# A change to a kernel

A Trainium2 kernel in raw Bass. Each change is traced through the code before it is run; then its result is given, and at the end why.

## The inputs

From the reference program:

~~~python
D_MODEL = 1024
BATCH = 1
SEQ = 256
DEPTH = 1
MOBA_HEADS = 8
HEAD_DIM = 64
MOBA_WIDTH = MOBA_HEADS * HEAD_DIM
MOBA_BLOCK = 256
MOBA_TOPK = 3
MOBA_Q_CHUNK = 32
ROPE_THETA = 500000.0
ROPE_DIM = HEAD_DIM // 4
RWKV_HEADS = 8
RWKV_WIDTH = RWKV_HEADS * HEAD_DIM
RWKV_DECAY_LORA = 64
RWKV_AAA_LORA = 64
RWKV_GATE_LORA = 128
RWKV_SHIFT_WIDTH = 3 * RWKV_WIDTH + RWKV_DECAY_LORA + RWKV_AAA_LORA + RWKV_GATE_LORA
GN_EPS = 64e-5
IN_SIZES = (MOBA_WIDTH, MOBA_WIDTH, MOBA_WIDTH, RWKV_SHIFT_WIDTH, 2 * D_MODEL)
IN_WIDTH = sum(IN_SIZES)
PEER_HEADS = 8
PEER_NKEYS = 128
PEER_EXPERTS = PEER_NKEYS * PEER_NKEYS
PEER_QDIM = 256
PEER_HALF = PEER_QDIM // 2
PEER_TOPK = 16
PEER_CHUNK = 128
RMS_EPS = 1e-6
NEG_INF = -1e30
DEPTH_2 = 2
N_A = DEPTH_2 // 2
N_B = DEPTH_2 - N_A
H_A = 4
DK_A = D_MODEL // H_A
DV_A = 2 * DK_A
WIDTH_A = H_A * DV_A
CHUNK = 128
ROPE_BASE_A = 10000.0
H_B = 16
QK_NOPE = 128
QK_ROPE = 64
V_HEAD = 128
Q_LORA = 768
KV_LORA = 512
Q_BLOCK = 128
def setup_inputs(seed=0):
    out = dict(first_inputs(seed))
    for name, value in second_inputs(seed + 1).items():
        if name != "x":
            out[name + "_2"] = value
    return out
def setup_inputs(seed=0):
    import zlib
    import numpy as np
    out = dict(_drawn_inputs(seed))
    spreads = {}
    factors = {'b_ada': 3.608,
     'norm1_g': 5.059,
     'q_norm_g': 8.0,
     'k_norm_g': 8.0,
     'rwkv_w2': 6.539,
     'rwkv_k_k': 7.695,
     'rwkv_k_a': 4.041,
     'rwkv_ln_g': 8.0,
     'rwkv_ln_b': 32.715,
     'norm2_g': 3.908,
     'b_q_norm_2': 8.0,
     'kv_norm_2': 8.0}
    for name, (base, spread) in spreads.items():
        noise = np.random.default_rng([zlib.crc32(name.encode()), seed]).standard_normal(out[name].shape)
        drawn = base * np.exp(spread * noise) if base else spread * noise
        out[name] = __import__('jax').numpy.asarray(drawn.astype(out[name].dtype))
    for name, factor in factors.items():
        out[name] = (out[name] * factor).astype(out[name].dtype)
    return out
~~~

## The kernel

This version passes the check below. Parts that the changes do not touch are left out, as marked.

~~~python
import concourse.bass as bass
from concourse import mybir
from concourse.alu_op_type import AluOpType as ALU
from contextlib import ExitStack
import numpy as np
F32 = mybir.dt.float32
F32R = mybir.dt.float32r
I32 = mybir.dt.int32
U32 = mybir.dt.uint32
ACT = mybir.ActivationFunctionType
AX = mybir.AxisListType
P = 128
T = 256
# ... lines 14 to 47 left out
BASE = MANY * PIECE
PEER_BASE = FEW * PIECE
ARENA = 36200
# ... lines 51 to 65 left out
    for _ in range(4):
# ... lines 67 to 87 left out
CHUNKS = chunk_order()
LATER = CHUNKS.index(("a_qk", 0))
def chunk_size(c):
    kt, nf, _ = WEIGHTS[CHUNKS[c][0]]
# ... lines 92 to 101 left out
        elif c in mixed:
# ... lines 103 to 111 left out
def chunk_rounds():
    n, rounds = [0] * MANY, []
    for c in range(len(CHUNKS)):
# ... lines 115 to 122 left out
def dma_order():
    lo, hi = CHUNKS.index(("in_v", 0)), CHUNKS.index(("adr", 15)) + 1
    def free(c):
        return chunk_before(c) + (0.5 if CHUNKS[c][0] == "adr" else -1.5)
    return list(range(lo)) + sorted(range(lo, hi), key=free) + list(range(hi, len(CHUNKS)))
# ... lines 128 to 135 left out
        self.at, self.bank, self.zero, self.dry = {}, {}, zero, True
    def on(self, name):
        if self.dry:
            return self.at.get(name, (self.zero, 1))
        return self.at[name]
class Lane:
    def __init__(self, q, sem, marks):
        self.q, self.sem, self.marks, self.n, self.met = q, sem, marks, 0, {}
    def wait_ge(self, sem, v):
        if v > self.met.get(sem.name, 0):
            self.met[sem.name] = v
            self.q.wait_ge(sem, v)
    def up(self, name=None):
        self.n += 1
        if name is not None:
            self.mark(name)
        return self.sem, 1
    def mark(self, name):
        self.marks.at[name] = (self.sem, self.n)
    def last(self):
        return self.sem, self.n
class Arena:
    def __init__(self, t, lo, hi):
        self.t, self.at, self.hi = t, lo, hi
    def take(self, n):
        o = self.at
        self.at += n
        assert self.at <= self.hi, (self.at, self.hi)
        return self.t[:, o:o + n]
# ... lines 165 to 168 left out
def bc(ap, n):
    return ap.unsqueeze(1).broadcast_to([P, n, T])
# ... lines 171 to 176 left out
class Mem:
    def __init__(self, nc, ctx, D, out):
        def sbuf(name, shape, dt=F32):
            return ctx.enter_context(nc.sbuf_tensor(name, shape, dt))
        def sem(name):
            return ctx.enter_context(nc.semaphore(name))
        self.D, self.out = D, out
        self.ar, self.con, self.vec = sbuf("ar", [P, ARENA]), sbuf("con", [P, C1W]), sbuf("vec", [P, VECW])
# ... lines 185 to 187 left out
        self.RL = sbuf("RL", [P, 16 * T], F32R)[:, :].rearrange("p (k t) -> p k t", k=16)
        self.WH, self.WL = sbuf("WH", [P, NS * PIECE], F32R), sbuf("WL", [P, NS * PIECE], F32R)
        self.ps = [ctx.enter_context(nc.psum_tensor(f"ps{i}", [P, 512], F32)) for i in range(8)]
        self.pe_done, self.dve_done, self.act_done, self.pool_done = (
# ... lines 192 to 197 stand in the diff
        self.peer()
        self.layer_a()
        self.layer_b()
    def cst(self, name, lo=0, hi=None):
        o, w = C1[name]
        return self.con[:, o + lo:o + (w if hi is None else hi)]
    def vc(self, name, i=0, n=1):
        o, _ = VEC[name]
        return self.vec[:, o + i:o + i + n]
    def m4(self, name):
        return self.cst(name).unsqueeze(1).broadcast_to([P, 4, P])
    def tile(self, name):
        return self.ps[self.marks.bank.get(name, 0)][:, :]
    def chunk(self, c):
        s = chunk_slot(c)
        o = s * PIECE if c >= LATER or s < FEW else self.extra_at + (s - FEW) * PIECE
        return self.ar[:, o:o + chunk_size(c)]
    def loaded(self, c):
        return self.slot_loaded[chunk_slot(c)], 16 * ROUND[c]
    def front(self):
        ar = self.ar
        A = Arena(ar, FEW * PIECE, ARENA)
        self.cA, self.sA, self.tS = A.take(T), A.take(T), A.take(256).rearrange("p (q i) -> p q i", q=4)
        self.cwide = ar[:, A.at:A.at + 1024]
# ... lines 222 to 229 left out
        self.XN = ar[:, xn_at:xn_at + 2048].rearrange("p (k t) -> p k t", k=8)
        self.XM = ar[:, xn_at + 2048:xn_at + 4096].rearrange("p (k t) -> p k t", k=8)
# ... lines 232 to 238 left out
        R = Arena(ar, prep_at, A.at)
# ... lines 240 to 245 left out
        L = Arena(ar, lora_at, lora_at + 1536)
# ... lines 247 to 252 left out
        S = Arena(ar, places_at, A.at)
# ... lines 254 to 259 left out
        Q = Arena(ar, st_at, st_at + 2048)
# ... lines 261 to 263 left out
        self.sqH, self.rsH = ar[:, places_at:places_at + 2048].rearrange("p (k t) -> p k t", k=8), self.Ysq[:, 0, :]
        self.MIX = ar[:, prep_at:prep_at + 2048].rearrange("p (k t) -> p k t", k=8)
# ... lines 266 to 270 left out
    def peer(self):
        ar, RH, RL = self.ar, self.RH, self.RL
        third = 32 * T
        self.H = ar[:, PEER_BASE:PEER_BASE + 3 * third].rearrange("p (i t) -> p i t", t=T)
        at = PEER_BASE + 2 * third
        self.Qp = Arena(ar, at, ARENA).tiles(16)
        self.S = ar[:, at + 4096:at + 8192].rearrange("p (a g n) -> p a g n", a=2, g=16)
        M = Arena(ar, at, at + 4096)
        self.cand = M.take(2048).rearrange("p (h x) -> p h x", h=8)
        self.top = M.take(256).rearrange("p (g k) -> p g k", g=16)
        self.ti = M.take(256).bitcast(U32).rearrange("p (g k) -> p g k", g=16)
        self.tif = M.take(256).rearrange("p (h a k) -> p h a k", h=8, a=2)
        self.bs = M.take(128).rearrange("p (h k) -> p h k", h=8)
        self.bj = M.take(128).bitcast(U32).rearrange("p (h k) -> p h k", h=8)
        self.raw, self.fi = M.take(128).bitcast(U32), M.take(128)
# ... lines 286 to 294 stand in the diff
        B = Arena(self.ar, BASE, ARENA)
        K2B = B.take(512)
        self.keep = B.at
        K2 = B.take(2048)
        self.K2, self.K2B = K2, K2B
        self.cosA, self.sinA, self.dec = K2[:, 0:T], K2[:, T:2 * T], K2[:, 512:2048]
        self.cosB, self.sinB = K2B[:, 0:T], K2B[:, T:2 * T]
        self.QK = B.tiles(16)
        self.V2 = B.take(4096).rearrange("p (t f) -> p t f", t=2)
        self.Gs = B.tiles(16)
        self.tb = [B.tiles(4) for _ in range(2)]
        self.sgA = [B.tiles(2) for _ in range(2)]
        self.PT = [B.take(384) for _ in range(4)]
        self.meanA, self.rsdA = B.take(T), B.take(T)
        self.diag = [B.take(128) for _ in range(8)]
# ... lines 310 to 312 left out
    def layer_b(self):
        B = Arena(self.ar, self.keep, ARENA)
        self.kr, self.Kn = B.tiles(2), B.tiles(16)
        self.V3 = B.take(4096).rearrange("p (t f) -> p t f", t=2)
        self.Qr = B.tiles(8)
        at = B.at
        self.Qn = B.tiles(16)
        Bn = Arena(self.ar, at, B.at)
        self.lat, self.Ql, self.sq6 = Bn.tiles(4), Bn.tiles(6), Bn.tiles(6)
        self.rsdB, self.meanB = B.take(T), B.take(T)
        self.sr = B.tiles(2)
        self.sgB = [B.tiles(2) for _ in range(2)]
        self.att3 = [B.take(384) for _ in range(3)], [B.take(384) for _ in range(2)]
        self.GB = B.tiles(16)
        self.lnB = flat(self.V3)[:, 0:2048].rearrange("p (k t) -> p k t", k=8)
class Feed:
    def __init__(self, split):
        self.split, self.issued, self.taken, self.ni, self.nt = split, 0, 0, 0, 0
    def take(self):
        while self.issued < len(CHUNKS) and self.ni - self.nt < NS and self.issued - self.taken < FEW:
            name, j = CHUNKS[self.issued]
            if name not in RAW:
                if self.split is not None:
                    self.split(self.ni, name, j)
                self.ni += 1
            self.issued += 1
        n = self.nt
        if CHUNKS[self.taken][0] not in RAW:
            self.nt += 1
        self.taken += 1
        return n
def low_on_gpsimd(name, j):
    return name == "in_g" or name == "u" and j < 32 and j % 4 != 3
def split_views(m, n, name, j):
    kt, nf, _ = WEIGHTS[name]
    c = CHUNKS.index((name, j))
# ... lines 349 to 355 left out
        kt, nf, _ = WEIGHTS[SPLIT[x][0]]
# ... lines 357 to 362 left out
        for _ in range(2 * nf - 1):
# ... lines 364 to 372 left out
        for _ in range(3):
# ... lines 374 to 387 left out
    for _ in range(n):
        next(steps, None)
def finish(steps):
    for _ in steps:
        pass
def beside(main, side, ratio):
    due = 0.0
    for _ in main:
        due += ratio
        while due >= 1:
            due -= 1
            next(side, None)
def tensor_program(q, m):
    p = Lane(q, m.pe_done, m.marks)
    on, cst, small = m.marks.on, m.cst, m.small
    ident, ones, blk = cst("ident"), cst("ones"), cst("blk")
    RH, RL = m.RH, m.RL
# ... lines 405 to 411 left out
        m.marks.bank[name] = b
        return m.ps[b][:, :]
    def bank(name, of=ring):
        b = of["ids"][of["at"] % len(of["ids"])]
        of["at"] = (of["at"] + 1) % len(of["ids"])
        return give(b, name)
    def mm(o, pairs, start=True, stop=True, skip=False):
        for i, (l, r) in enumerate(pairs):
            ins = q.matmul(o, l, r, start=start and i == 0, stop=stop and i == len(pairs) - 1, skip_group_check=skip)
        return ins
# ... lines 422 to 426 left out
    def take():
        n = feed.take()
        name, j = SPLIT[n]
        _, _, h, l, halves = split_views(m, n, name, j)
        return n, h, l, halves
# ... lines 432 to 480 left out
    def colsum(tile, x, nk, need):
        p.wait_ge(*on(need))
        mm(bank(tile)[:, 0:T], [(ones, x[:, k, :]) for k in range(nk)]).then_inc(*p.up(tile))
    def tile_sums(tag, f, last, sq, x=None):
# ... lines 485 to 490 left out
        ins = mm(b[:, T:2 * T], [(ones, sq[:, f, :])], start=f == 0 and x is None, stop=f == last, skip=True)
        if f == last:
            ins.then_inc(*p.up((tag, "sums")))
    def blksum(tag, src, need):
        s2 = flat(src)
        for f in range(2):
            b = bank((tag, f))
            p.wait_ge(*on(need))
            mm(b, [(blk, s2[:, f * 512:(f + 1) * 512])]).then_inc(*p.up((tag, f)))
# ... lines 500 to 504 left out
    def spread(tag, rows, need):
# ... lines 506 to 508 left out
        for g in range(2):
            if g == 1:
                p.wait_ge(*p.last())
            for f, o in zip(range(0, 4, 2), banks):
                s = slice(32 * (f + g), 32 * (f + g) + 32)
                mm(o[:, g * w:(g + 1) * w], [(cst("spread")[s, :], rows[s, :])]).then_inc(*p.up((tag, f)))
    def ada(j):
# ... lines 516 to 520 left out
        p.wait_ge(*m.loaded(c))
# ... lines 522 to 531 left out
    def attention(tag, heads, dv, parts, vof, base, pts, scs, need):
        def scores(h):
# ... lines 534 to 538 left out
            mm(b[:, 128:384], [(x[:, 128:256], k[:, 0:256]) for x, k in pr]).then_inc(*p.up((tag, "sc", h)))
# ... lines 540 to 545 left out
        def values(h):
# ... lines 547 to 550 left out
            mm(b[o:o + dv, 128:256], [(vof(h, 1), pts[h % 2][:, 256:384])], start=False).then_inc(*p.up((tag, "va", h)))
# ... lines 552 to 655 left out
    def states():
        ST, U, WT = m.ST, m.U0, m.WT
        beT, kdT, vT = (m.turned[n] for n in ("be", "kd", "v"))
        for c in range(8):
# ... lines 660 to 681 left out
            if c < 7:
                p.wait_ge(*on(("out", ("ws", c, 1))))
                outer(bs, beT, lambda par, k, f: U[rb:rb + 32, hf, par, k, :], False).then_inc(*p.up(("state mm", c)))
            if c % 4 == 3:
# ... lines 686 to 688 left out
                for g in gs:
                    p.wait_ge(*on(("out", ("ar", g))))
# ... lines 691 to 714 left out
    def partners(f):
# ... lines 716 to 719 left out
        mm(b, [(cst("rotA"), m.qk[:, f:f + 2, :])]).then_inc(*p.up(("rotA", f)))
    def y_sum(tag, hf, src, need):
        b = bank((tag, hf))
        p.wait_ge(*on(need))
        mm(b4(b), [(blk, src[:, :, hf * P:(hf + 1) * P])]).then_inc(*p.up((tag, hf)))
# ... lines 725 to 727 left out
    def front():
# ... lines 729 to 733 left out
        mm(bank(("norm1",))[:, 0:T], [(ones, m.rs)]).then_inc(*p.up(("norm1",)))
# ... lines 735 to 767 left out
        ring["ids"], ring["at"] = [0, 1, 2, 3, 4, 7], 0
# ... lines 769 to 779 left out
        at = attention("moba", 8, 64, lambda h: [(head(m.qk[:, 0:4, :], h), head(m.qk[:, 4:8, :], h))],
                       lambda h, kt: m.Vt[:, kt, 64 * h:64 * h + 64], lambda h: 64 * (h % 2), m.att1[1], m.att1[0],
                       ["qk ready"])
        for i, _ in enumerate(states()):
# ... lines 784 to 801 left out
        ring["ids"], ring["at"] = list(range(7)), 0
# ... lines 803 to 825 left out
        for _ in range(16):
# ... lines 827 to 829 left out
    def up(b_):
        for r in range(16):
            n, h, l, halves = take()
            tile = ("up", b_, r)
            b = bank(tile)
            for i, (x, z) in enumerate(halves):
                p.wait_ge(*on(("lo", n, i)))
                for e in range(2):
                    fs = slice(e * P, (e + 1) * P)
                    ins = mm3(b[:, e * T:(e + 1) * T], [(h[:, k, fs], l[:, k, fs], RH[:, k, :], RL[:, k, :])
                                                        for k in range(x, z)], start=i == 0 and e == 0,
                              stop=i == 1 and e == 1, skip=True)
                    if e == 0:
                        yield
# ... lines 844 to 858 stand in the diff
        for r in range(16):
            n, h, l, _ = take()
            p.wait_ge(*on(("hidden lo", b_, r)))
            xh, xl = m.HG[r % 2]
            end = b_ == 3 and r == 15
            for e, tt in ((0, 0), (1, 0), (0, 1), (1, 1)) if end else ((0, 0), (0, 1), (1, 0), (1, 1)):
                p.wait_ge(*on(("lo", n, e)))
                ts = slice(tt * P, (tt + 1) * P)
                for dh in range(2):
                    ds = slice(dh * 512, dh * 512 + 512)
                    ins = mm3(acc[tt * 2 + dh], [(xh[:, e, ts], xl[:, e, ts], h[:, e, ds], l[:, e, ds])],
                              start=b_ == 1 and r == 0 and e == 0, stop=end and e == 1)
                ins.then_inc(*p.up(("down", b_, r)))
                if end and e == 1:
                    p.mark(("down tokens", tt))
                if tt == 1:
                    p.mark(("used", n, e))
                yield
    def peer():
        proj("wq", 0, by="xs2")
        feed.take()
        p.wait_ge(*m.loaded(CHUNKS.index(("sub", 0))))
        p.wait_ge(*on(("out", ("wq", 14))))
        sub = m.chunk(CHUNKS.index(("sub", 0)))
        for tt in range(2):
            for g in range(0, 16, 4):
                tile = ("keys", tt, g)
                b = bank(tile)
                for k in range(4):
                    ins = mm(b[:, k * P:(k + 1) * P], [(m.Qp[:, g + k, tt * P:(tt + 1) * P], sub[:, (g + k) * P:(g + k + 1) * P])])
                ins.then_inc(*p.up(tile))
        p.mark("sub used")
        ring["ids"], ring["at"] = [0, 1, 2, 3], 0
        finish(up(0))
        finish(up(1))
        for tt in range(2):
            b = bank(("ids", tt))
            p.wait_ge(*on("routed"))
            for i in range(3):
                ins = q.transpose(b[:, i * P:(i + 1) * P], m.res[tt][i], ident)
# ... lines 899 to 912 stand in the diff
            holder[4 + i] = ("down", i)
        banks = [bank(("turn back", k)) for k in range(0, 8, 2)]
        for tt in range(2):
            p.wait_ge(*on(("out", ("down", 2 * tt))))
            p.wait_ge(*on(("out", ("down", 2 * tt + 1))))
# ... lines 918 to 922 left out
        ring["ids"], ring["at"] = list(range(7)), 0
# ... lines 924 to 932 left out
    def retention():
        proj("a_qk", 0, by="xs3")
        steps = tok_steps("a_v", 0)
        for h in range(4):
# ... lines 937 to 940 left out
            mm(b[:, 0:256], [(k[:, d, 0:128], x[:, d, :]) for d in range(2)])
            mm(b[:, 256:384], [(k[:, d, 128:256], x[:, d, 128:256]) for d in range(2)]).then_inc(*p.up(("ret", h)))
        finish(steps)
        steps = proj_steps("a_g", 0)
        for j in range(8):
            some(steps, 4)
            if j < 4:
# ... lines 948 to 950 left out
                for tt in range(2):
                    b = bank(("ret o", j, tt))
                    mm(b, [(w[:, tt * P:(tt + 1) * P], m.V2[:, 0, c])] + [(w[:, 256:384], m.V2[:, 1, c])] * tt
                       ).then_inc(*p.up(("ret o", j, tt)))
            elif j >= 5:
                for h in (0, 1) if j == 5 else (j - 4,):
                    for f in range(0, 4, 2):
# ... lines 958 to 960 left out
                        for g in range(2):
                            for tt in range(2):
                                o = g * T + tt * P
                                ins = mm(b[:, o:o + P], [(m.oT[h][:, tt, (f + g) * P:(f + g + 1) * P], m.diag[2 * h + tt])])
# ... lines 965 to 968 left out
    def rotB(tag, x, need):
# ... lines 970 to 972 left out
        mm(b[:, 0:n * T], [(cst("rotB"), x)]).then_inc(*p.up((tag, "rot")))
# ... lines 974 to 997 left out
        for _ in attention("mla", 16, 128, parts, lambda h, kt: m.V3[:, kt, h * P:(h + 1) * P], lambda h: 0, m.att3[1],
                           m.att3[0], ["qr roped"]):
# ... lines 1000 to 1008 left out
def scalar_program(q, m):
    a = Lane(q, m.act_done, m.marks)
    on, cst, vc, small, tile = m.marks.on, m.cst, m.vc, m.small, m.tile
    RH, RL = m.RH, m.RL
    def AC(o, x, f, name=None, apart=False, **k):
        if not apart:
            a.wait_ge(*a.last())
        q.activation(o, x, f, **k).then_inc(*a.up(name))
    def hi(n, name, j):
        c, src, h, l, halves = split_views(m, n, name, j)
        a.wait_ge(*m.loaded(c))
        for i, (x, z) in enumerate(halves):
            if n >= NS:
                a.wait_ge(*on(("used", n - NS, half_over(n, i))))
            q.activation(h[:, x:z, :], src[:, x:z, :], ACT.Copy).then_inc(*a.up(("hi", n, i)))
# ... lines 1024 to 1026 left out
    def copies(dst):
        def each(t, f, n):
            a.wait_ge(*on(t))
            q.activation(dst[:, f:f + n, :], tile(t)[:, 0:n * T].rearrange("p (n t) -> p n t", n=n),
                         ACT.Copy).then_inc(*a.up(("out", t)))
        return each
    def token_copies(dst):
        def each(t, tt, f, n):
            a.wait_ge(*on(t))
            q.activation(dst[:, tt, f:f + n], tile(t)[:, 0:n], ACT.Copy).then_inc(*a.up(("out", t)))
        return each
    def split_act(tag, src, k0, *need):
# ... lines 1039 to 1041 left out
        for x in range(0, nk, 4):
            z = min(x + 4, nk)
            q.activation(RH[:, k0 + x:k0 + z, :], src[:, x:z, :], ACT.Copy).then_inc(*a.up((tag, "hi", x)))
# ... lines 1045 to 1052 left out
        AC(o, x, ACT.Sqrt, name, scale=1.0 / n, bias=cst("eps", eps, eps + 1))
# ... lines 1054 to 1057 left out
    def ada_rows(j):
# ... lines 1059 to 1061 left out
        q.activation(m.ada_rows[j % 2], tile(("ada", j))[:, 0:256], ACT.Copy).then_inc(*a.up(("out", ("ada", j))))
# ... lines 1063 to 1093 left out
    def front():
# ... lines 1095 to 1114 left out
        for _ in range(7):
# ... lines 1116 to 1194 left out
        at = attention("moba", 8, evac, m.att1[1], m.att1[0])
# ... lines 1196 to 1215 left out
        for x in range(0, 8, 4):
            some(steps, 8)
            a.wait_ge(*on(("mix", x + 2)))
            q.activation(RH[:, x:x + 4, :], m.MIX[:, x:x + 4, :], ACT.Copy).then_inc(*a.up(("mixs", "hi", x)))
# ... lines 1220 to 1232 left out
    def turned(nm):
        for h in range(2):
            t = ("turned", nm, h)
            a.wait_ge(*on(t))
            AC(m.turned[nm][:, h, :], tile(t), ACT.Copy, ("out", t))
    def beside_recurrence():
        yield from walk_tok("in_v", feed, token_copies(m.Vt))
        def queries(t, f, n):
# ... lines 1241 to 1244 left out
            q.activation(m.qk[:, f:f + n, :], b, ACT.Copy, scale=vc("kg" if i else "qg")).then_inc(*a.up(("out", t)))
        yield
        qk = walk("in_qk", feed, queries)
        for nm in ("v", "al", "be", "kd"):
            if nm == "v":
                a.wait_ge(*on("bonus ready"))
# ... lines 1251 to 1256 left out
        def half_tanh(t, f, n):
            a.wait_ge(*on(t))
            a.wait_ge(*on(("yk", 3) if f < 4 else ("ar", 3) if f < 8 else ("wt", 3)))
# ... lines 1260 to 1263 left out
        for _ in range(16):
# ... lines 1265 to 1267 left out
    def group(g):
# ... lines 1269 to 1271 left out
        def copy(o, t, b):
            a.wait_ge(*on(t))
            q.activation(o, b, ACT.Copy).then_inc(*a.up(("out", t)))
# ... lines 1275 to 1297 left out
    def up(b_):
        for r in range(16):
            feed.take()
            yield
            yield
            yield
            t = ("up", b_, r)
            a.wait_ge(*on(t))
            if b_ == 3:
                a.wait_ge(*on("ids ready"))
            elif b_ == 2:
                a.wait_ge(*on(("hidden lo", 1, r)))
            i0 = 32 * PLACE[b_] + 2 * r
            q.activation(m.H[:, i0:i0 + 2, :], tile(t).rearrange("p (n t) -> p n t", n=2),
                         ACT.Gelu).then_inc(*a.up(("out", t)))
            yield
    def down(b_, before=None):
        def pair(r):
            a.wait_ge(*on(("gated", b_ // 2, T - 8)))
            if r >= 2:
                a.wait_ge(*on(("down", b_, r - 2)))
            elif before is not None:
                a.wait_ge(*on(("down", before, 14 + r)))
            i0 = 32 * PLACE[b_] + 2 * r
            q.activation(m.HG[r % 2][0], m.H[:, i0:i0 + 2, :], ACT.Copy).then_inc(*a.up(("hidden hi", b_, r)))
        pair(0)
        for r in range(16):
            feed.take()
            if r < 15:
                pair(r + 1)
            yield
# ... lines 1329 to 1334 stand in the diff
                yield
            for _ in range(2):
                yield
            gf = m.res[tt][2].rearrange("p (h k) -> p h k", h=8)
            a.wait_ge(*on(("best", tt)))
            AC(gf, gf, ACT.Exp, ("best exp", tt))
# ... lines 1341 to 1345 left out
    def peer():
        proj("wq", copies(m.Qp))
        feed.take()
        for tt in range(2):
            for g in range(0, 16, 4):
                t = ("keys", tt, g)
                a.wait_ge(*on(t))
                AC(m.S[:, tt, g:g + 4, :], b4(tile(t)), ACT.Copy, ("out", t))
        r = routing()
# ... lines 1355 to 1361 stand in the diff
        finish(down(2, 0))
        finish(down(3, 2))
        for tt in range(2):
            a.wait_ge(*on(("down tokens", tt)))
            AC(m.ot[:, tt, 512:1024], m.ps[4 + tt * 2 + 1][:, :], ACT.Copy, ("out", ("down", tt * 2 + 1)))
        for k in range(0, 8, 2):
            a.wait_ge(*on(("x peer", k + 1)))
            q.activation(RH[:, k:k + 2, :], m.X[:, k:k + 2, :], ACT.Copy).then_inc(*a.up(("xs3", "hi", k)))
        barrier(2)
    def retention():
        proj("a_qk")
        def values(t, tt, f, n):
            a.wait_ge(*on(t))
            i = 4 * (f // 512) + 2 * (f // 256 % 2) + tt
            q.activation(m.V2[:, tt, f:f + n], tile(t)[:, 0:n], ACT.Copy,
# ... lines 1377 to 1384 left out
        def heads_out(h):
            o = (8 + 4 * h) % 16
            a.wait_ge(*on(("o retention", h)))
            q.activation(RH[:, o:o + 4, :], m.oA[:, 4 * h:4 * h + 4, :], ACT.Copy).then_inc(*a.up(("os", "hi", h)))
        steps = walk("a_g", feed, silu)
        for j in range(8):
            some(steps, 4)
            if j < 4:
                for tt in range(2):
# ... lines 1394 to 1396 left out
                    AC(m.tb[tt][:, 0:2, :], pairs(tile(t)), ACT.Square, ("o squared", j), accum_out=m.o_squares[:, i:i + 1])
                    q.activation(m.oT[j][:, tt, :], tile(t), ACT.Copy).then_inc(*a.up(("out", t)))
            if j == 3:
                a.wait_ge(*a.last())
# ... lines 1401 to 1413 left out
    def layer_norm(l, sq, mean, rsd):
        tag = ("ln", l)
        AC(small[:, 48:49], cst("eps", 0, 1), ACT.Sqrt)
        a.wait_ge(*on((tag, "sums")))
        AC(mean, m.ps[7][:, 0:T], ACT.Square, (tag, "mean squared"), scale=1.0 / 1024)
        root(rsd, (tag, "var"), rsd, 1, 2, (tag, "root"))
    def mla():
        def with_squares(dst, tag, at, *need):
            def each(t, f, n):
# ... lines 1423 to 1427 left out
                q.activation(dst[:, g:g + 2, :], b, ACT.Copy).then_inc(*a.up(("out", t)))
            return each
        def sum_root(tag, n):
            root(m.rsdB, (tag, "ms"), tile((tag, "ms"))[:, 0:T], n, 0, (tag, "root"))
            a.mark(("out", (tag, "ms")))
        def gate(t, f, n):
            i = f // 2
            a.wait_ge(*on(t))
            if i >= 2:
                a.wait_ge(*on(("out", ("b_g", f - 4))))
            q.activation(m.sgB[i % 2], pairs(tile(t)), ACT.Tanh, scale=0.5).then_inc(*a.up(("tanh b", f)))
# ... lines 1439 to 1454 left out
        def heads_out(i):
            o = (8 + 2 * i) % 16
            a.wait_ge(*on(("o gated", i)))
            q.activation(RH[:, o:o + 2, :], m.Qn[:, 2 * i:2 * i + 2, :], ACT.Copy).then_inc(*a.up(("os2", "hi", i)))
        at = attention("mla", 16, lambda h, b, name: AC(m.Qn[:, h, :], b[:, 0:256], ACT.Copy, name), m.att3[1], m.att3[0])
        for i, _ in enumerate(at):
# ... lines 1461 to 1476 left out
def vector_program(q, m):
    v = Lane(q, m.dve_done, m.marks)
    on, cst, vc, small, mod, tile = m.marks.on, m.cst, m.vc, m.small, m.mod, m.tile
    RH, RL = m.RH, m.RL
    def TT(o, x, y, op, name=None):
        v.wait_ge(*v.last())
        q.tensor_tensor(o, x, y, op).then_inc(*v.up(name))
    def TS(o, x, s1, s2, op0, op1, name=None):
        v.wait_ge(*v.last())
# ... lines 1486 to 1489 left out
    def STT(o, x, s, y, op0, op1, name=None):
        v.wait_ge(*v.last())
        q.scalar_tensor_tensor(o, x, s, y, op0, op1).then_inc(*v.up(name))
    def CP(o, x, name=None):
        v.wait_ge(*v.last())
        q.tensor_copy(o, x).then_inc(*v.up(name))
    def REC(o, x, name=None):
        v.wait_ge(*v.last())
# ... lines 1498 to 1521 left out
    def scaled(tag, dst, x, scale, rsd, k0, k1):
        v.wait_ge(*v.last())
# ... lines 1524 to 1534 left out
    def attention(tag, heads, scaled_scores, scs):
        def scores(h):
# ... lines 1537 to 1544 left out
            v.wait_ge(*v.last())
            q.reduce_max(n[:, 0:1], s[:, 0:128], AX.X, negate=True).then_inc(*v.up())
            q.reduce_max(n[:, 1:2], s[:, 128:384], AX.X, negate=True).then_inc(*v.up((tag, "max", h)))
        def weights(h):
# ... lines 1549 to 1552 left out
            v.wait_ge(*v.last())
# ... lines 1554 to 1567 left out
    def front():
# ... lines 1569 to 1595 left out
        for _ in range(7):
            feed.take()
        v.wait_ge(*v.last())
# ... lines 1599 to 1622 left out
        def keyed(x):
            v.wait_ge(*v.last())
# ... lines 1625 to 1651 left out
        v.wait_ge(*v.last())
# ... lines 1653 to 1666 left out
        at = attention("moba", 8, scaled_scores, m.att1[0])
        scaled_0 = y_scaled(0)
        for i, _ in enumerate(states()):
# ... lines 1670 to 1735 left out
    def beside_recurrence():
        yield from walk_tok("in_v", feed)
        for f in range(0, 4, 2):
# ... lines 1739 to 1741 left out
            q.tensor_tensor(m.Aa[:, f:f + 2, :], pairs(tile(t)), m.zv[:, f:f + 2, :], ALU.mult).then_inc(*v.up("bonus ready"))
# ... lines 1743 to 1745 left out
        for _ in range(4):
# ... lines 1747 to 1751 left out
    def dot_chunks():
        for j in range(16):
# ... lines 1754 to 1756 left out
            v.wait_ge(*m.loaded(c))
# ... lines 1758 to 1763 left out
    def queries(i):
# ... lines 1765 to 1773 left out
        if 6 <= i < 10:
# ... lines 1775 to 1777 left out
            v.wait_ge(*on("rope ready"))
# ... lines 1779 to 1790 left out
    def y_scaled(hf):
# ... lines 1792 to 1796 left out
        v.wait_ge(*v.last())
# ... lines 1798 to 1806 left out
    def group(g):
# ... lines 1808 to 1828 left out
        masked(m.AR[g], ("ar", g), "m32i")
# ... lines 1830 to 1841 left out
    def states():
        ST, U, Yy = m.ST, m.U0, m.Yy
        v.wait_ge(*v.last())
        q.memset(ST[:, 0, :, :], 0.0).then_inc(*v.up(("state", 0)))
        tS = m.tS
        for c in range(8):
# ... lines 1848 to 1855 left out
            if c < 7:
                v.wait_ge(*on(("state mm", c)))
                TT(tS, tile(("state", c))[:, 0:256].rearrange("p (q i) -> p q i", q=4), ST[:, c, :, :], ALU.add,
                   ("out", ("state", c)))
                TT(ST[:, c + 1, :, :], tS, m.state_decay[:, :, c:c + 1].broadcast_to([P, 4, 64]), ALU.mult, ("state", c + 1))
# ... lines 1861 to 1867 left out
    def up(b_):
        for _ in range(16):
            feed.take()
            yield
# ... lines 1872 to 1904 stand in the diff
            h, l = m.HG[r % 2]
            v.wait_ge(*on(("hidden hi", b_, r)))
            i0 = 32 * PLACE[b_] + 2 * r
            q.tensor_tensor(l, m.H[:, i0:i0 + 2, :], h.bitcast(F32), ALU.subtract).then_inc(*v.up(("hidden lo", b_, r)))
        pair(0)
        for r in range(16):
            feed.take()
            if r < 15:
                pair(r + 1)
            yield
            yield
            yield
            yield
    def top16(rows):
        n = len(rows)
        for r in range(2):
            s8 = slice(8 * r, 8 * r + 8)
            for i, (src, vals, idx) in enumerate(rows):
                v.wait_ge(v.sem, v.n - n + 1 if r else v.n - i)
                q.max(vals[:, s8], src).then_inc(*v.up())
            for i, (src, vals, idx) in enumerate(rows):
                v.wait_ge(v.sem, v.n - n + 1)
                q.max_index(idx[:, s8], vals[:, s8], src).then_inc(*v.up())
            if r == 0:
                for i, (src, vals, idx) in enumerate(rows):
                    v.wait_ge(v.sem, v.n - n + 1)
                    q.match_replace(src, vals[:, s8], src, -3.0e38).then_inc(*v.up())
    def routing():
        S, top, ti, tif, cand, bs, bj = m.S, m.top, m.ti, m.tif, m.cand, m.bs, m.bj
        for tt in range(2):
# ... lines 1935 to 1939 left out
            for h in range(0, 8, 4):
                v.wait_ge(*v.last())
                q.tensor_tensor(cand[:, h:h + 4, :].rearrange("p h (a b) -> p h a b", a=16),
                                tv[:, h:h + 4, 0, :].unsqueeze(3).broadcast_to([P, 4, 16, 16]),
                                tv[:, h:h + 4, 1, :].unsqueeze(2).broadcast_to([P, 4, 16, 16]), ALU.add).then_inc(*v.up())
                v.wait_ge(*v.last())
# ... lines 1946 to 1948 left out
            TT(gf, bs, bs[:, :, 0:1].broadcast_to([P, 8, 16]), ALU.subtract, ("best", tt))
# ... lines 1950 to 1952 left out
            TT(gf, gf, small[:, 40:48].unsqueeze(2).broadcast_to([P, 8, 16]), ALU.mult)
# ... lines 1954 to 1957 left out
            for a in range(2):
                v.wait_ge(*v.last())
# ... lines 1960 to 1964 left out
                TT(o3, m.fi.unsqueeze(2).broadcast_to([P, 128, 16]),
                   cst("iota", 0, 16).unsqueeze(1).broadcast_to([P, 128, 16]), ALU.is_equal)
                yield
                v.wait_ge(*v.last())
                o4 = oh.rearrange("p (h x k) -> p h x k", h=8, k=16)
                q.tensor_tensor(o4, o4, tif[:, :, a, :].unsqueeze(2).broadcast_to([P, 8, 16, 16]), ALU.mult).then_inc(*v.up())
                yield
                v.wait_ge(*v.last())
                q.reduce_sum(m.res[tt][a], o3, AX.X).then_inc(*v.up("routed"))
                yield
    def peer():
# ... lines 1976 to 1979 left out
        beside(up(0), r, 0.25)
        beside(up(1), r, 0.25)
        finish(r)
        for tt in range(2):
            t = ("ids", tt)
            ts = slice(tt * P, (tt + 1) * P)
# ... lines 1986 to 1999 stand in the diff
            v.wait_ge(*on(("down tokens", tt)))
            CP(m.ot[:, tt, 0:512], m.ps[4 + tt * 2][:, :], ("out", ("down", tt * 2)))
        for k in range(0, 8, 2):
            t = ("turn back", k)
# ... lines 2004 to 2007 left out
            v.mark(("out", t))
# ... lines 2009 to 2012 left out
        v.mark("xs3")
# ... lines 2014 to 2019 left out
    def layer_norm(l, tag, sq, mean, rsd, out):
# ... lines 2021 to 2037 left out
        v.mark(tag)
    def retention():
# ... lines 2040 to 2055 left out
        for h in range(4):
# ... lines 2057 to 2063 left out
            v.wait_ge(*v.last())
# ... lines 2065 to 2069 left out
        def gated(h):
# ... lines 2071 to 2075 left out
            v.mark(("o retention", h))
# ... lines 2077 to 2081 left out
        for j in range(8):
            some(steps, 4)
            if j == 3:
                v.wait_ge(*on("o roots"))
                REC(m.o_squares, m.o_squares)
                v.wait_ge(*v.last())
# ... lines 2088 to 2107 left out
    def rms(tag, x, nk, gname):
        v.wait_ge(*on((tag, "root")))
        REC(m.rsdB, m.rsdB)
        v.wait_ge(*v.last())
# ... lines 2112 to 2121 left out
    def mla():
# ... lines 2123 to 2135 left out
        def gate(t, f, n):
            v.wait_ge(*on(("tanh b", f)))
            STT(m.GB[:, f:f + 2, :], m.sgB[f // 2 % 2], 1.0, pairs(tile(t)), ALU.add, ALU.mult, ("out", t))
# ... lines 2139 to 2147 left out
        fill = chain(walk("uqn", feed, None, range(1, 8)), walk("b_g", feed, gate, range(1, 8)))
        def gated(i):
            o = m.Qn[:, 2 * i:2 * i + 2, :]
            v.wait_ge(*on(("out", ("mla", "va", 2 * i + 1))))
            STT(o, o, 0.5, m.GB[:, 2 * i:2 * i + 2, :], ALU.mult, ALU.mult, ("o gated", i))
        def scaled_scores(h, s, b):
            STT(s, b[:, 0:384], float(192.0 ** -0.5), cst("mask3"), ALU.mult, ALU.add)
# ... lines 2155 to 2159 left out
        for i, _ in enumerate(attention("mla", 16, scaled_scores, m.att3[0])):
            some(fill)
            if i % 3 == 2 and i // 3 >= 11:
                gated(i // 3 - 11)
# ... lines 2164 to 2168 left out
        v.mark("os2")
# ... lines 2170 to 2175 left out
    v.mark("dve end")
def gpsimd_program(q, m):
    g = Lane(q, m.pool_done, m.marks)
    on, cst, small = m.marks.on, m.cst, m.small
# ... lines 2180 to 2188 left out
    def barrier(n):
        g.mark(("all", n, "pool"))
# ... lines 2191 to 2195 left out
    take_until(CHUNKS.index(("wq", 0)))
    barrier(1)
    take_until(CHUNKS.index(("v", 16)))
    barrier(2)
    barrier(3)
    g.mark("pool end")
def sync_program(q, m):
    s = Lane(q, m.stored, m.marks)
    on = m.marks.on
    q.dma_start(m.Xt[:, :], m.D["xT"]).then_inc(m.x_load, 16)
    for c in dma_order():
        name, j = CHUNKS[c]
        before = chunk_before(c)
        if before is not None:
            b_name, b_j = CHUNKS[before]
            if b_name in ("ada", "adr"):
                s.wait_ge(*on((b_name, b_j)))
            elif b_name == "sub":
                s.wait_ge(*on("sub used"))
            else:
                s.wait_ge(*on(("lo", SPLIT.index((b_name, b_j)), 1)))
        if c == CHUNKS.index(("in_rkv", KRV[1])):
            for dst, src in ((m.lw[:, 0:512], m.D["w2a2"]), (m.lw[:, 512:1024], m.D["g2"]), (m.con[:, C1A:], m.D["con"][:, C1A:]),
                             (m.sA.bitcast(I32), m.D["pos"]), (m.w0[0:1, :], m.D["w0row"])):
                q.dma_start(dst, src).then_inc(m.lora_loads, 16)
            s.wait_ge(*on(("ada sum", 7)))
            q.dma_start(m.cwide, m.D["cwide"]).then_inc(m.c_load, 16)
# ... lines 2223 to 2228 stand in the diff
            for dst, x, z in ((m.K2[:, 0:512], 0, 512), (m.K2B, 512, 1024), (m.K2[:, 512:2048], 1024, 2560)):
                q.dma_start(dst, m.D["con2"][:, x:z]).then_inc(m.table_loads, 16)
        q.dma_start(m.chunk(c), m.D[name][j]).then_inc(m.slot_loaded[chunk_slot(c)], 16)
    for k in range(0, 8, 2):
        s.wait_ge(*on(("result", k + 1)))
        q.dma_start(m.out[:, k * T:(k + 2) * T], m.Xt[:, k * T:(k + 2) * T]).then_inc(m.stored, 16)
# ... lines 2235 to 2242 left out
    s.wait_ge(m.stored, 64)
SPLIT = [x for x in CHUNKS if x[0] not in RAW]
# ... lines 2245 to 2267 left out
def constants():
# ... lines 2269 to 2297 left out
    put("iota", col * np.ones((P, 1)))
# ... lines 2299 to 2328 left out
    def tile(w, nf):
        k, f = w.shape
        kt, nch = k // P, f // (nf * P)
        return np.ascontiguousarray(w.reshape(kt, P, nch, nf * P).transpose(2, 1, 0, 3)).reshape(nch, P, kt * nf * P)
# ... lines 2333 to 2360 left out
    up = i["kv_w_up_2"].reshape(512, 16, 256)
# ... lines 2362 to 2413 left out
~~~

## The check

Each version is built for the chip and then run in the instruction-level simulator with its race detector on. The run must end, and the outputs must be finite and agree with the reference within bounds. A version can fail by a data race, a semaphore race, a deadlock, NaN or inf, wrong values, a read of memory that it has not written, or a refusal by the build. The simulator fills memory that was never written with NaN and refuses most reads of bytes that still belong to an earlier tile.

## Change 1, to the kernel above

~~~diff
--- before.py
+++ after.py
@@ -192,6 +192,8 @@
             sem(n) for n in ("pe_done", "dve_done", "act_done", "pool_done"))
         self.vec_load, self.x_load, self.con_load, self.lora_loads, self.c_load, self.table_loads, self.stored = (
             sem(n) for n in ("vec_load", "x_load", "con_load", "lora_loads", "c_load", "table_loads", "stored"))
+        self.gate_stored, self.gate_loaded = ([sem(f"gate{i}_{n}") for i in range(k)] for n, k in (("stored", 2), ("loaded", 4)))
+        self.far = nc.dram_tensor("far_gates", [P, 64 * T], F32, kind="Internal").ap()
         self.slot_loaded = [sem(f"slot{i}_loaded") for i in range(MANY)]
         self.marks = Marks(self.vec_load)
         self.front()
@@ -286,9 +288,11 @@
         self.res = [[M.take(128) for _ in range(3)] for _ in range(2)]
         B = Arena(ar, PEER_BASE + 3 * third, ARENA)
         self.ids = B.take(3 * T).rearrange("p (a t) -> p a t", a=3)
-        self.rows_j = [B.take(128 * 8).rearrange("p (t j) -> p t j", t=8) for _ in range(2)]
-        self.eq_i = [B.take(64 * 8).rearrange("p (t i) -> p t i", t=8) for _ in range(2)]
-        self.rows_i = [B.take(64 * 8).rearrange("p (t i) -> p t i", t=8) for _ in range(2)]
+        at = B.at
+        self.rows_j = [B.take(P * 8).rearrange("p (t j) -> p t j", t=8) for _ in range(2)]
+        self.rows_i = [B.take(P * 4).rearrange("p (t i) -> p t i", t=4) for _ in range(2)]
+        self.gate_out = [B.take(512) for _ in range(2)]
+        self.gate_in = [ar[:, at + 1024 * k:at + 1024 * k + 1024] for k in range(4)]
         self.HG = [(RH[:, 8 + 2 * i:10 + 2 * i, :], RL[:, 8 + 2 * i:10 + 2 * i, :]) for i in range(2)]
         self.ot = ar[:, PEER_BASE + third + 2048:PEER_BASE + third + 4096].rearrange("p (t d) -> p t d", t=2)
     def layer_a(self):
@@ -844,15 +848,14 @@
                 ins.then_inc(*p.up(tile))
                 p.mark(("used", n, i))
                 yield
-    def gate(g):
-        for t in range(0, T, 8):
-            b = bank(("gate", g, t)).rearrange("p (i t) -> p i t", t=8)
-            p.wait_ge(*on(("rows j", g, t)))
-            p.wait_ge(*on(("rows i", g, t)))
-            s = t // 8 % 2
-            for j in range(8):
-                ins = mm(b[:, :, j], [(m.rows_j[s][:, j, :], m.rows_i[s][:, j, :])])
-            ins.then_inc(*p.up(("gate", g, t)))
+    def gate():
+        for t in range(0, T, 4):
+            b = bank(("gate", t)).rearrange("p (i t) -> p i t", t=4)
+            p.wait_ge(*on(("rows j", t // 8 * 8)))
+            p.wait_ge(*on(("rows i", t)))
+            for j in range(4):
+                ins = mm(b[:, :, j], [(m.rows_j[t // 8 % 2][:, t % 8 + j, :], m.rows_i[t // 4 % 2][:, j, :])])
+            ins.then_inc(*p.up(("gate", t)))
             yield
     acc = [m.ps[4 + i][:, :] for i in range(4)]
     def down(b_):
@@ -899,14 +902,12 @@
             ins.then_inc(*p.up(("ids", tt)))
         for i in range(4):
             p.wait_ge(*on(("out", holder[4 + i])))
-        g0 = gate(0)
-        beside(up(3), g0, 0.5)
-        finish(g0)
+        g = gate()
+        beside(up(3), g, 1)
+        finish(g)
         finish(down(1))
         finish(up(2))
-        g1 = gate(1)
-        beside(down(0), g1, 0.5)
-        finish(g1)
+        finish(down(0))
         finish(down(2))
         finish(down(3))
         for i in range(4):
@@ -1329,6 +1330,18 @@
             yield
             yield
             yield
+    def far_gates():
+        for t in range(0, T, 4):
+            s, o = t // 8 % 2, t // 4 % 2 * T
+            b = ("gate", t)
+            if o == 0 and t >= 16:
+                a.wait_ge(m.gate_stored[s], 16 * (t // 16))
+            a.wait_ge(*on(b))
+            AC(m.gate_out[s][:, o:o + T], tile(b)[:, T:2 * T], ACT.Copy, ("far gate", t))
+            if o > 0:
+                a.wait_ge(*a.last())
+                q.dma_start(m.far[:, 64 * (t - 4):64 * (t + 4)], m.gate_out[s]).then_inc(m.gate_stored[s], 16)
+            yield
     def routing():
         for tt in range(2):
             for _ in range(4):
@@ -1355,7 +1368,9 @@
         beside(up(0), r, 0.25)
         beside(up(1), r, 0.25)
         finish(r)
-        finish(up(3))
+        g = far_gates()
+        beside(up(3), g, 1)
+        finish(g)
         finish(down(1))
         finish(up(2))
         finish(down(0, 1))
@@ -1872,33 +1887,44 @@
             yield
             yield
             yield
-    def gate(g):
-        def build(t):
-            s = t // 8 % 2
+    def gate():
+        def rows_j(t):
             if t >= 16:
-                v.wait_ge(*on(("gate", g, t - 16)))
-            elif g > 0:
-                v.wait_ge(*on(("gate", g - 1, T + t - 16)))
+                v.wait_ge(*on(("gate", t - 12)))
             v.wait_ge(*on("ids ready"))
-            q.tensor_tensor(m.eq_i[s], cst("iota", 64 * g, 64 * g + 64).unsqueeze(1).broadcast_to([P, 8, 64]),
-                            m.ids[:, 0, t:t + 8].unsqueeze(2).broadcast_to([P, 8, 64]),
-                            ALU.is_equal).then_inc(*v.up(("eq", g, t)))
-            q.tensor_tensor(m.rows_j[s], cst("iota").unsqueeze(1).broadcast_to([P, 8, P]),
+            q.tensor_tensor(m.rows_j[t // 8 % 2], cst("iota").unsqueeze(1).broadcast_to([P, 8, P]),
                             m.ids[:, 1, t:t + 8].unsqueeze(2).broadcast_to([P, 8, P]),
-                            ALU.is_equal).then_inc(*v.up(("rows j", g, t)))
-            v.wait_ge(*on(("eq", g, t)))
-            q.tensor_tensor(m.rows_i[s], m.eq_i[s], m.ids[:, 2, t:t + 8].unsqueeze(2).broadcast_to([P, 8, 64]),
-                            ALU.mult).then_inc(*v.up(("rows i", g, t)))
-        build(0)
+                            ALU.is_equal).then_inc(*v.up(("rows j", t)))
+        def rows_i(t):
+            if t >= 8:
+                v.wait_ge(*on(("gate", t - 8)))
+            v.wait_ge(*on("ids ready"))
+            for x in range(4):
+                q.tensor_scalar(m.rows_i[t // 4 % 2][:, x, :], cst("iota"), m.ids[:, 0, t + x:t + x + 1],
+                                m.ids[:, 2, t + x:t + x + 1], ALU.is_equal, ALU.mult).then_inc(*v.up(("rows i", t)))
+        rows_j(0)
+        rows_i(0)
+        for t in range(0, T, 4):
+            n = t + 4
+            if n < T:
+                if n % 8 == 0:
+                    rows_j(n)
+                rows_i(n)
+            hv = m.H[:, 0:64, t:t + 4]
+            b = ("gate", t)
+            v.wait_ge(*on(("far gate", t)))
+            v.wait_ge(*on(("out", ("up", 1, 15))))
+            q.tensor_tensor(hv, hv, tile(b)[:, 0:T].rearrange("p (i t) -> p i t", t=4), ALU.mult).then_inc(*v.up(("gated", 0, t)))
+            v.mark(("out", b))
+            yield
+    def far_gated():
         for t in range(0, T, 8):
-            if t + 8 < T:
-                build(t + 8)
-            hv = m.H[:, 32 * g:32 * g + 64, t:t + 8]
-            b = ("gate", g, t)
-            v.wait_ge(*on(b))
-            v.wait_ge(*on(("out", ("up", 1 + g, 15))))
-            q.tensor_tensor(hv, hv, tile(b).rearrange("p (i t) -> p i t", t=8), ALU.mult).then_inc(*v.up(("gated", g, t)))
-            v.mark(("out", b))
+            k = t // 16
+            hv = m.H[:, 32:96, t:t + 8].rearrange("p i (b t) -> p i b t", b=2)
+            v.wait_ge(m.gate_loaded[k % 4], 16 * (k // 4 + 1))
+            v.wait_ge(*on(("out", ("up", 2, 15))))
+            q.tensor_tensor(hv, hv, m.gate_in[k % 4][:, 64 * (t % 16):64 * (t % 16) + 512].rearrange("p (b i t) -> p i b t", b=2, t=4),
+                            ALU.mult).then_inc(*v.up(("gated", 1, t)))
             yield
     def down(b_):
         def pair(r):
@@ -1986,14 +2012,14 @@
             v.wait_ge(*on(t))
             CP(m.ids[:, :, ts], tile(t)[:, 0:384].rearrange("p (a t) -> p a t", a=3), ("out", t))
         v.mark("ids ready")
-        g0 = gate(0)
-        beside(up(3), g0, 0.5)
-        finish(g0)
+        g = gate()
+        beside(up(3), g, 1)
+        finish(g)
         finish(down(1))
         finish(up(2))
-        g1 = gate(1)
-        beside(down(0), g1, 0.5)
-        finish(g1)
+        g = far_gated()
+        beside(down(0), g, 0.5)
+        finish(g)
         finish(down(2))
         finish(down(3))
         for tt in range(2):
@@ -2223,6 +2249,14 @@
         if c == CHUNKS.index(("wo", 0)):
             s.wait_ge(*on(("moba", "sc", 7)))
             q.dma_start(m.Xt[:, :], m.D["xT"]).then_inc(m.x_load, 16)
+        if c == CHUNKS.index(("u", 32)):
+            s.wait_ge(*on(("gate", T - 4)))
+            for x in range(2):
+                s.wait_ge(m.gate_stored[x], 16 * (T // 16))
+        for k in range(4) if (name, j) == ("u", 32) else range(j, j + 1) if name == "v" and 4 <= j < 16 else ():
+            if k >= 4:
+                s.wait_ge(*on(("gated", 1, 16 * (k - 4) + 8)))
+            q.dma_start(m.gate_in[k % 4], m.far[:, 1024 * k:1024 * k + 1024]).then_inc(m.gate_loaded[k % 4], 16)
         if c == LATER + FEW:
             s.wait_ge(*on(("hidden lo", 0, 15)))
             s.wait_ge(*on(("hidden lo", 2, 0)))
~~~

### Trace

1. The diff in order.
   - Hunk 1: new semaphores `gate_stored` (2) and `gate_loaded` (4), and DRAM `far` [P, 64*T].
   - Hunk 2: `eq_i` goes, `rows_i` becomes [P, 4, 128] ×2, `gate_out` 2×512 is added, and `gate_in` 4×1024 is laid over the same words.
   - Hunks 3, 4 (tensor): one `gate()` in steps of 4 tokens covering all 128 row ids, run beside `up(3)`; `gate(1)` beside `down(0)` goes.
   - Hunks 5, 6 (scalar): `far_gates()` copies bank columns T:2T to `gate_out` and stores them.
   - Hunks 7, 8 (vector): `rows_j`/`rows_i`, near gating in steps of 4, and `far_gated()` beside `down(0)`.
   - Hunk 9 (sync): loads of `gate_in[k % 4]` before `u` 32 and `v` 4 to 15.

2. Space. Old words after `ids`: 2·1024 + 2·512 + 2·512 = 4096. New: 2·1024 (`rows_j`) + 2·512 (`rows_i`) + 2·512 (`gate_out`) = 4096. `gate_in` spans 4·1024 = 4096 from the same `at`. The arena's end is unchanged.

3. Shapes.
   - `b` is 512 columns seen as i=128, t=4. `b[:, :, j]` receives 128 columns, with `rows_j[...][:, t % 8 + j, :]` as stationary and `rows_i[...][:, j, :]` as moving operand, both [128, 128]. Output fits one bank.
   - At t=4, j=3 the index is 7, within 8.
   - Near half `tile(b)[:, 0:T]` is i 0..63 × 4 and matches `m.H[:, 0:64, t:t + 4]`. Far half is i 64..127.
   - `tensor_scalar` takes two [P, 1] scalars from `ids`, both fp32: the same dtype, as the Trainium skill's page "VectorE: DVE Perf Modes" requires.

4. Far layout. At t=4, o=256, the store goes to `far[:, 0:512]` holding (b=2, i=64, t=4). At t=252, it goes to `far[:, 15872:16384]`, the end of 64·256. `far_gated` at t=8 reads `gate_in[0][:, 512:1024]` as `(b i t)` with b=2, t=4, so i=64, and `hv` is split into b, t alike. Values land correctly.

5. Does a rebuilt one-hot slot overwrite one still being read? `rows_j(16)` waits `("gate", 4)`, the last user of slot 0. `rows_i(8)` waits `("gate", 0)`, the previous user of its slot. `("rows i", t)` is marked by all four increments, and the last mark stands, so the tensor wait covers all four. This closes.

6. Is `gate_out` reused too early? At t=16, s=0, the wait is `gate_stored[0]` ≥ 16, the store after t=4. At t=240, s=0, it is 16·15 = 240. Each semaphore has one store in flight. The store itself follows `a.wait_ge(*a.last())`. This closes.

7. Do scalar and vector read one PSUM bank together? The vector multiply waits `("far gate", t)`, and `("out", b)` is marked only by the vector after its own read. So the two reads are ordered. The lines of `give` that wait on a holder are left out.

8. Interleaving with `up(3)`. Tensor yields 4 per round, 64 in all, against 64 gate steps. Scalar does three far copies, the `Gelu`, then the fourth; tensor completes `up` r in the same place, after gates 0, 4, 8. The vector's first step builds rows 0 and 4 before it waits for far gate 0. No cycle appears among these.

9. Sync loads. `u` 32 waits `("gate", T - 4)` and both `gate_stored` ≥ 256 = 16 stores × 16. That frees `rows_j`, `rows_i` and `gate_out`, and completes `far`. For k=4, the wait is `("gated", 1, 8)`, the last reader of `gate_in[0]`; for k=15 it is `("gated", 1, 184)`. Could the vector block on the split of `v` j before it has emitted that gating? `Feed.take` runs at most FEW ahead. Later layouts bound FEW·PIECE, but taking the lead as 2 (FEW read as 3) leaves 2(j−2) = 2j−4 far steps emitted before that split, against 2(j−4)+2 = 2j−6 needed. FEW itself is in left-out lines, so this closes only on that reading.

10. Who waits for the end of the near gating? Old `gate(g)` stepped by 8, so its last mark was `("gated", g, 248)`. The scalar's `down`, which the diff does not touch, has `a.wait_ge(*on(("gated", b_ // 2, T - 8)))`. New `far_gated` still steps by 8, so for group 1 the value 248 is still the last. New `gate()` steps by 4: `for t in range(0, T, 4)` with `v.up(("gated", 0, t))`, whose last mark is `("gated", 0, 252)`. The key 248 exists, so nothing raises, but it names the last multiply but one.

11. Last trips by hand.
    - Vector, t=248: `rows_i(252)` four instructions, then the multiply for tokens 248..251, count V, named `("gated", 0, 248)`. A later trip t=252 waits `("far gate", 252)` and multiplies `m.H[:, 0:64, 252:256]` in place with a count above V.
    - Scalar: the far copy for 252, a wait on its own count, the last `dma_start`, then `down(1)`. `pair(0)` waits only for V; `before` is None, and r=0 skips the `("down", ...)` wait. It then reads `m.H[:, i0:i0 + 2, :]`, all 256 tokens.

12. Is the row range shared? `PLACE` is left out. The gating of group 0 must cover blocks 0 and 1 in rows 0..63, because `down` waits on `b_ // 2` and the multiply waits `("up", 1, 15)`. So block 1's pair lies within rows 0..63, and columns 252..255 are both written by the vector and read by the scalar engine.

13. Could another wait order them? The scalar's earlier waits in this stretch are on tensor's `("gate", 252)`. That gate follows `rows i 252`, which the vector emits before V. `feed.take` in `down(1)` comes after `pair(0)`. The tensor's `("hidden lo", 1, r)` wait is downstream of the copy. The vector's own program order does not protect the scalar's read. The far copy on scalar releases the vector multiply, yet nothing returns from that multiply to scalar. The skill's overview page says engines run in parallel and synchronise only through semaphores, so the two accesses are unordered.

14. Consequence if the read comes first: the high part for tokens 252..255 is ungated. The low part is then gated minus ungated, so the sum may even come out close; either way the access itself is unordered.

15. Weighing. Shapes, stores, loads and slots hold. The missing order between the t=252 multiply and the scalar's first `down(1)` copies exists on every schedule, and overlapping `H` words with a write are involved. The forecast is that the race detector reports a data race on `H` between the vector engine and the scalar engine.

Verdict before the run: it fails with a data race (chance of passing: 4 in 100).

### Result

The version failed with a data race.

~~~text
RaceCondition: Single-core race (core 0)
READ(ar) without proper synchronization with prior op WRITE(ar) which is DVE instruction #1078, but this READ is only synchronized with DVE instructions through #1077.
Prior Instruction I-4909 : DVE TensorTensor wait:S[act_done]>=493 out=[dt.float32@ar_set+6396:[[36200, 128], [256, 64], [1, 4]]] in=[dt.float32@ar_set+6396:[[36200, 128], [256, 64], [1, 4]], dt.float32@ps1_set:[[512, 128], [1, 256]]] op=AluOpType.mult  update:S[dve_done]++1
Current Instruction I-1741 : ACT Activation wait:S[dve_done]>=1077 out=[dt.float32r@RH_set+2048:[[4096, 128], [1, 512]]] in=[dt.float32@ar_set+14336:[[36200, 128], [1, 512]], 0, 1, 0] func=ActivationFunctionType.Copy  update:S[act_done]++1
~~~

## Trying a fix

Steps 10 to 13 found this. DVE #1078 is the t=252 multiply, writing from column 6396; I-1741, waiting for 1077, is `down(1)`'s `pair(0)` read at 14336. The key ending in `T - 8` must become `T - 4` for group 0; group 1 still steps by 8.

~~~diff
--- before.py
+++ after.py
@@ -1315,5 +1315,5 @@
     def down(b_, before=None):
         def pair(r):
-            a.wait_ge(*on(("gated", b_ // 2, T - 8)))
+            a.wait_ge(*on(("gated", b_ // 2, T - 8 if b_ > 1 else T - 4)))
             if r >= 2:
                 a.wait_ge(*on(("down", b_, r - 2)))
~~~

The scalar copies of blocks 0 and 1 now wait for count 1078, after the last near multiply. That multiply needs only far gate 252, already issued by the scalar engine, so no cycle forms. No space or count changes. Far gating still ends at 248. The remaining risk is a second fault in the far path's DMA order or in left-out lines, which the first stop may have hidden; the printed waits there look complete. Chance of passing: 86 in 100.

The patched version passed the check.

The pass confirms the added wait in the simulator; the patched version was not run on a chip. It cures the fault and gives up no part of the change: the scalar engine waits for one more multiply, which it needs. Two wordings are too strong. The multiply does not need "only far gate 252": it also waits on `("out", ("up", 1, 15))`, issued earlier still. Nor "must" the key change: marking the old key after the last near multiply would also do.

## Why change 1 failed

The rule that decides the case: a wait on a count covers the instructions up to that count, and a later one on the same engine is not ordered by it. Before the change the trip at `T - 8` was the last, so its mark covered every column.

The overview page of the Trainium skill says engines synchronise only through semaphores and calls unsynchronised access a real hazard. A chip is therefore exposed too; how far its values would move was not run.

The trace in hindsight. The forecast was right. Steps 10 and 11 decided it, and both hold; step 13 ruled out a path through tensor's gate 252.

Step 9 rested on a guess at FEW and on the left-out chunk order, and step 7 left `give` open. The patched version keeps those lines and passes, which settles both doubts for the simulator. Step 12 inferred block 1's rows without `PLACE`; the read in the message bears that out, at rows 32 and 33.

To carry over. When a change alters the step of a loop whose marks carry the loop index, look for every wait that names the last index by arithmetic, such as `T - 8`. Recompute which trip it now names, including waits in functions the diff leaves alone.
